# A change to a kernel

A Trainium2 kernel in Tile. Each change is traced through the code before it is run; then its result is given, and at the end why.

## The inputs

From the reference program:

~~~python
D_MODEL = 1024
BATCH = 1
SEQ = 256
DEPTH = 2
HEAD_DIM = 64
ATTN_HEADS_PER_GROUP = 8
DILATED_GROUPS = ((128, 1), (512, 4), (2048, 16))
N_GROUPS = 3
ATTN_QKV_WIDTH = N_GROUPS * ATTN_HEADS_PER_GROUP * HEAD_DIM
ATTN_OUT_WIDTH = ATTN_HEADS_PER_GROUP * HEAD_DIM
ROPE_THETA = 10000.0
BAND_BLOCK = 128
LRU_WIDTH = D_MODEL
LRU_BLOCKS = 16
LRU_BLOCK_DIM = LRU_WIDTH // LRU_BLOCKS
LRU_CONV_WIDTH = 4
LRU_C = 8.0
CONV_WIDTH = D_MODEL
CONV_KERNEL = 31
MLP_HIDDEN = 4 * D_MODEL
N_BRANCHES = 3
N_IN = 3 * ATTN_QKV_WIDTH + 2 * LRU_WIDTH + 2 * CONV_WIDTH + N_BRANCHES * D_MODEL
IN_SPLITS = (ATTN_QKV_WIDTH, 2 * ATTN_QKV_WIDTH, 3 * ATTN_QKV_WIDTH,
             3 * ATTN_QKV_WIDTH + LRU_WIDTH, 3 * ATTN_QKV_WIDTH + 2 * LRU_WIDTH,
             3 * ATTN_QKV_WIDTH + 2 * LRU_WIDTH + 2 * CONV_WIDTH)
EPS = 1e-6
NEG_INF = -1e30
kernel_name = 'hybrid_dilated_attn_rglru_conformer_gated_trunk'
~~~

The reference program's inputs, by name, type and shape:

~~~text
x: float32 [1, 256, 1024]
positions: int32 [1, 256]
norm_mix_pre: float32 [2, 1024]
norm_mix_post: float32 [2, 1024]
norm_mlp_pre: float32 [2, 1024]
norm_mlp_post: float32 [2, 1024]
w_in: float32 [2, 1024, 11776]
w_o_attn: float32 [2, 512, 1024]
lru_conv_w: float32 [2, 4, 1024]
lru_conv_b: float32 [2, 1024]
lru_wa: float32 [2, 16, 64, 64]
lru_ba: float32 [2, 1024]
lru_wx: float32 [2, 16, 64, 64]
lru_bx: float32 [2, 1024]
lru_lambda: float32 [2, 1024]
w_o_lru: float32 [2, 1024, 1024]
conv_dw_w: float32 [2, 31, 1024]
conv_dw_b: float32 [2, 1024]
conv_ln_g: float32 [2, 1024]
conv_ln_b: float32 [2, 1024]
w_o_conv: float32 [2, 1024, 1024]
w_out: float32 [2, 1024, 1024]
w_mlp_up: float32 [2, 1024, 4096]
w_mlp_down: float32 [2, 4096, 1024]
~~~

## The kernel

This version passes the check below.

~~~python
from contextlib import ExitStack
import concourse.bass as bass
import concourse.tile as tile
from concourse import mybir
from concourse._compat import with_exitstack
F32 = mybir.dt.float32
F32R = mybir.dt.float32r
I32 = mybir.dt.int32
AF = mybir.ActivationFunctionType
OP = mybir.AluOpType
P = 128
T = 256
D = 1024
L = 2
H = 8
NTAP = 31
EPS = 1e-6
CHUNK = 2048
HALF = CHUNK // 2
TAP0, BA, BX, LNG, LNB = 0, 248, 256, 264, 272
NHALF = 280
CW, CB, LAM, DWB = 280, 312, 320, 328
NPAR = 336
C_M0, C_M1, C_INV = 0, 384, 1152
NCONST = 1153
TWO_PI_BIG = (25856.0, -120.0, -0.0732421875, 0.0002593994140625, 9.98377799987793e-07,
              -2.7066562324762344e-09)
TWO_PI = (6.283203125, -1.7814338207244873e-05, -3.4824552130885422e-09)
ROUND = 12582912.0
PI = 3.14159250
def chunk_plan():
    q0, k0, v0, lx0, lg0, gl0, br0 = 0, 1536, 3072, 4608, 5632, 6656, 8704
    plan = []
    def ws(name, mat, c0, c1=None):
        plan.append((name, "ws", mat, (c0, c0 + P if c1 is None else c1)))
    def qk(j):
        for g in range(3):
            for nm, base in (("q", q0), ("k", k0)):
                plan.append((f"{nm}{g}{j}", "rope", "w_in", base + g * 512 + j * 256))
    def v():
        for g in range(3):
            for kb in range(2):
                plan.append((f"v{g}{kb}", "as", "w_in", (kb, v0 + g * 512)))
    for i in range(8):
        ws(f"glu{i}", "w_in", gl0 + i * P, gl0 + D + i * P)
        if i % 2 == 1:
            ws(f"lx{i // 2}", "w_in", lx0 + (i // 2) * 256)
    for j in range(4):
        ws(f"lg{j}", "w_in", lg0 + j * 256)
    qk(0)
    for j in range(4):
        ws(f"gb{j}", "w_in", br0 + D + j * 256)
        ws(f"ob{j}", "w_o_lru", j * 256)
    v()
    qk(1)
    for n in ("ga", "gc"):
        for j in range(4):
            ws(f"{n}{j}", "w_in", br0 + (0 if n == "ga" else 2 * D) + j * 256)
    for c in range(2):
        plan.append((f"oa{c}", "oa", "w_o_attn", c * 512))
    for j in range(4):
        ws(f"oc{j}", "w_o_conv", j * 256)
    for c in range(2):
        for kb in range(2):
            plan.append((f"wo{c}{kb}", "as", "w_out", (kb, c * 512)))
    for kb in range(9):
        if kb < 8:
            ws(f"up{2 * kb}", "w_mlp_up", (2 * kb) * 256)
            ws(f"up{2 * kb + 1}", "w_mlp_up", (2 * kb + 1) * 256)
        if kb > 0:
            for c in range(2):
                plan.append((f"dn{kb - 1}{c}", "as", "w_mlp_down", (kb - 1, c * 512)))
    return plan
PLAN = chunk_plan()
NCH = len(PLAN)
CIDX = {p[0]: i for i, p in enumerate(PLAN)}
NSLOT = 28
NRAW = 3
NHI = 4
LATENCY = {"PE": 200, "ACT": 220, "DVE": 260, "POOL": 200, "DMA": 150}
SAME = {"PE": 0, "ACT": 110, "DVE": 60, "POOL": 60, "DMA": 0}
DMA_RATE = 0.36
DMA_DELAY = 2000
class Buf:
    def __init__(self, sch, pool, shape, dt, tag, name):
        self.sch, self.pool, self.shape, self.dt, self.tag, self.name = sch, pool, shape, dt, tag, name
        self.t = None
        self.log = []
        self.left = 0
        self.held = False
    def __getitem__(self, idx):
        if not isinstance(idx, tuple):
            idx = (idx,)
        reg, n = [], 1
        for i, d in enumerate(self.shape):
            e = idx[i] if i < len(idx) else slice(None)
            if isinstance(e, int):
                reg.append((e, e + 1))
            else:
                lo, hi, _ = e.indices(d)
                reg.append((lo, hi))
            if i:
                n *= reg[-1][1] - reg[-1][0]
        return View(self, tuple(reg), n, lambda t: t[idx])
    def all(self):
        return self[tuple(slice(None) for _ in self.shape)]
class View:
    def __init__(self, buf, reg, n, fn):
        self.buf, self.reg, self.n, self.fn = buf, reg, n, fn
    def map(self, f, n=None):
        g = self.fn
        return View(self.buf, self.reg, self.n if n is None else n, lambda t: f(g(t)))
    def f32(self):
        return self.map(lambda a: a.bitcast(F32))
    def ap(self):
        b = self.buf
        if b.t is None:
            b.t = b.pool.tile(list(b.shape), b.dt, tag=b.tag, name=b.name, bufs=b.sch.cap[b.tag])
        return self.fn(b.t)
    @property
    def psum(self):
        return self.buf.tag in ("mm", "tp", "sc")
class Op:
    __slots__ = ("eng", "cost", "fn", "bufs", "preds", "succs", "soft", "npred", "prio", "ready", "table", "idx",
                 "order")
def overlap(a, b):
    return all(x[0] < y[1] and y[0] < x[1] for x, y in zip(a, b))
class Sched:
    def __init__(self):
        self.ops, self.cap = [], {}
    def buf(self, pool, shape, dt, tag, name, cap):
        self.cap[tag] = cap
        return Buf(self, pool, tuple(shape), dt, tag, name)
    def op(self, eng, cost, fn, reads, writes, table=None):
        o = Op()
        o.eng, o.cost, o.fn, o.table, o.idx = eng, cost, fn, table, len(self.ops)
        o.succs, o.soft, o.bufs, o.order = [], [], [], []
        preds = set()
        for v, w in [(v, False) for v in reads] + [(v, True) for v in writes]:
            b = v.buf
            for reg, pw, p in b.log:
                if p is not o and (w or pw) and overlap(reg, v.reg):
                    preds.add(p)
            if b not in o.bufs:
                o.bufs.append(b)
                b.left += 1
        for v, w in [(v, False) for v in reads] + [(v, True) for v in writes]:
            v.buf.log.append((v.reg, w, o))
        o.preds = preds
        for p in preds:
            p.succs.append(o)
        self.ops.append(o)
        return o
    def follow(self, a, b):
        a.order.append(b)
        b.preds = b.preds | {a}
    def before(self, a, b):
        a.soft.append(b)
    def run(self):
        import heapq
        def lat(p, e):
            if p.eng == "DMA":
                return DMA_DELAY
            return SAME[e] if p.eng == e else LATENCY[p.eng]
        indeg = {}
        for o in self.ops:
            indeg[o] = 0
        nxt = {o: [(s, lat(o, s.eng)) for s in o.succs] + [(s, 0) for s in o.order] + [(s, 0) for s in o.soft]
               for o in self.ops}
        for o in self.ops:
            for s, _ in nxt[o]:
                indeg[s] += 1
        topo = [o for o in self.ops if indeg[o] == 0]
        for o in topo:
            for s, _ in nxt[o]:
                indeg[s] -= 1
                if indeg[s] == 0:
                    topo.append(s)
        assert len(topo) == len(self.ops), "cycle"
        for o in reversed(topo):
            o.prio = o.cost + max((q + s.prio for s, q in nxt[o]), default=0)
        engines = ("PE", "ACT", "DVE", "POOL", "DMA")
        ready = {e: [] for e in engines}
        free = {e: 0 for e in engines}
        room = dict(self.cap)
        table = None
        events = []
        for o in self.ops:
            o.npred = len(o.preds)
            o.ready = 0
            if o.npred == 0:
                heapq.heappush(events, (0, o.idx, "r", o))
        emitted, now, left = [], 0, len(self.ops)
        while left:
            while events and events[0][0] <= now:
                _, _, kind, o = heapq.heappop(events)
                if kind == "r":
                    heapq.heappush(ready[o.eng], (-o.prio, o.idx, o))
                elif kind == "f":
                    for b in o.bufs:
                        b.left -= 1
                        if b.left == 0:
                            room[b.tag] += 1
            for e in engines:
                if free[e] > now or not ready[e]:
                    continue
                skipped, pick = [], None
                while ready[e]:
                    item = heapq.heappop(ready[e])
                    o = item[2]
                    need = {}
                    for b in o.bufs:
                        if not b.held:
                            need[b.tag] = need.get(b.tag, 0) + 1
                    if all(room[t] >= k for t, k in need.items()):
                        pick = o
                        break
                    skipped.append(item)
                for item in skipped:
                    heapq.heappush(ready[e], item)
                if pick is None:
                    continue
                o = pick
                for b in o.bufs:
                    if not b.held:
                        b.held = True
                        room[b.tag] -= 1
                cost = o.cost
                if o.table is not None and o.table != table:
                    table = o.table
                    cost += 1280
                free[e] = now + cost
                emitted.append(o)
                left -= 1
                heapq.heappush(events, (now + cost, o.idx, "f", o))
                heapq.heappush(events, (now + cost, o.idx, "w", o))
                for s in o.order:
                    s.npred -= 1
                    s.ready = max(s.ready, now + cost)
                    if s.npred == 0:
                        heapq.heappush(events, (s.ready, s.idx, "r", s))
                for s in o.succs:
                    s.npred -= 1
                    s.ready = max(s.ready, now + cost + lat(o, s.eng))
                    if s.npred == 0:
                        heapq.heappush(events, (s.ready, s.idx, "r", s))
            if not left:
                break
            later = [f for f in free.values() if f > now]
            if events:
                later.append(max(events[0][0], now))
            later = [t for t in later if t > now or (events and events[0][0] <= now)]
            if not later:
                print(sorted(b.name for b in {b for o in self.ops for b in o.bufs} if b.held and b.left and b.tag == "s2"))
            assert later, ("no progress", room, [(e, ready[e][0][2].bufs[-1].name) for e in engines if ready[e]])
            now = min(later)
        self.span = now
        for o in emitted:
            o.fn()
@with_exitstack
def trunk_kernel(ctx: ExitStack, tc: tile.TileContext, x_d, pos_d, w_d, lruw_d, par_d, gain_d, const_d, id_d, out_d):
    nc = tc.nc
    cp = ctx.enter_context(tc.tile_pool(name="cp", bufs=1))
    wp = ctx.enter_context(tc.tile_pool(name="wp", bufs=1))
    sp = ctx.enter_context(tc.tile_pool(name="sp", bufs=1))
    pp = ctx.enter_context(tc.tile_pool(name="pp", bufs=1, space=bass.MemoryType.PSUM))
    S = Sched()
    def keep(name, shape, dt=F32):
        return S.buf(cp, shape, dt, name, name, 1)
    def slot(name, dt=F32, shape=(P, 2, T)):
        return S.buf(sp, shape, dt, "s2", name, NSLOT)
    def mm_ps(name, shape=(P, 2, T)):
        return S.buf(pp, shape, F32, "mm", name, 4)
    def tp_ps(name, shape=(P, 4, P)):
        return S.buf(pp, shape, F32, "tp", name, 2)
    def stat(name):
        return S.buf(sp, (P, 1), F32, "st", name, 32)
    def aps(*xs):
        return sum(isinstance(x, View) for x in xs)
    def val(x):
        return x.ap() if isinstance(x, View) else x
    def views(*xs):
        return [x for x in xs if isinstance(x, View)]
    TABLE = {AF.Exp: "e", AF.Tanh: "e", AF.Sqrt: "q", AF.Sin: "s"}
    def act(out, in_, func, scale=1.0, bias=0.0, accum=None):
        cost = 0.833 * in_.n + (51 if in_.psum else 93) + 93 * aps(scale, bias) + (95 if accum else 0)
        def fn():
            if func is AF.Copy and not isinstance(scale, View) and scale == 1.0:
                nc.scalar.copy(out.ap(), in_.ap())
                return
            kw = {}
            if isinstance(bias, View) or bias != 0.0:
                kw["bias"] = val(bias)
            if accum is not None:
                kw["accum_out"] = accum.ap()
            nc.scalar.activation(out.ap(), in_.ap(), func, scale=val(scale), **kw)
        return S.op("ACT", cost, fn, [in_] + views(scale, bias), [out] + views(accum), TABLE.get(func))
    def tt(out, a, b, op):
        return S.op("DVE", 1.042 * out.n + 68,
                    lambda: nc.vector.tensor_tensor(out=out.ap(), in0=a.ap(), in1=b.ap(), op=op), [a, b], [out])
    def stt(out, a, s, b, op0, op1):
        return S.op("DVE", 1.042 * out.n + 68 + 61 * aps(s),
                    lambda: nc.vector.scalar_tensor_tensor(out=out.ap(), in0=a.ap(), scalar=val(s), in1=b.ap(),
                                                           op0=op0, op1=op1), [a, b] + views(s), [out])
    def ts(out, a, s1, op0, s2=None, op1=None):
        rate = 1.042 if a.psum or out.psum else 0.521
        def fn():
            kw = {} if op1 is None else {"op1": op1}
            nc.vector.tensor_scalar(out=out.ap(), in0=a.ap(), scalar1=val(s1), scalar2=val(s2), op0=op0, **kw)
        return S.op("DVE", rate * out.n + 68 + 61 * aps(s1, s2), fn, [a] + views(s1, s2), [out])
    def recip(out, a):
        return S.op("DVE", 8.3 * out.n + 68, lambda: nc.vector.reciprocal(out=out.ap(), in_=a.ap()), [a], [out])
    def dma(eng, out, in_, nbytes, after=()):
        def fn():
            o = out.ap() if isinstance(out, View) else out
            i = in_.ap() if isinstance(in_, View) else in_
            eng.dma_start(out=o, in_=i)
        return S.op("DMA", max(nbytes / DMA_RATE / 1e3, 350), fn, views(in_), views(out))
    def memset(out, v):
        return S.op("POOL", 60 + 0.5 * out.n, lambda: nc.gpsimd.memset(out.ap(), v), [], [out])
    def matmuls(items):
        cost = 0
        reads, writes, seen = [], [], set()
        for out, lhs, rhs, start, stop in items:
            n = rhs.n
            cost += n * 0.4266 if lhs.buf.dt == F32R else n * 1.69
            for v, l in ((lhs, reads), (rhs, reads), (out, writes)):
                k = (id(v.buf), v.reg, l is writes)
                if k not in seen:
                    seen.add(k)
                    l.append(v)
        def fn():
            for out, lhs, rhs, start, stop in items:
                nc.tensor.matmul(out.ap(), lhsT=lhs.ap(), rhs=rhs.ap(), start=start, stop=stop)
        return S.op("PE", cost, fn, reads, writes)
    def transposes(items):
        def fn():
            for out, a in items:
                nc.tensor.transpose(out.ap(), a.ap(), ident.all().ap())
        return S.op("PE", 109 * len(items), fn, [a for _, a in items] + [ident.all()], [o for o, _ in items])
    last_main = [None]
    def main(items, *more):
        for it in (items,) + more:
            o = matmuls(it)
            if last_main[0] is not None:
                S.follow(last_main[0], o)
            last_main[0] = o
        return o
    def split(hi, lo, src, scale=None):
        if scale is None:
            act(hi, src, AF.Copy)
            tt(lo, src, hi.f32(), OP.subtract)
        else:
            act(hi, src, AF.Copy, scale=scale)
            stt(lo, src, scale, hi.f32(), OP.mult, OP.subtract)
    prepped = {}
    used = [0, 0]
    def weights(l, name):
        c = CIDX[name]
        assert c == used[l], (name, c, used[l])
        used[l] += 1
        nm = f"{name}_{l}"
        raw = S.buf(wp, (P, CHUNK), F32, "raw", f"raw_{nm}", NRAW)
        dma(nc.sync, raw.all(), w_d[l * NCH + c], CHUNK * P * 4)
        out = []
        for s in range(2):
            hi = S.buf(wp, (P, HALF), F32R, "whi", f"whi_{nm}{s}", NHI)
            lo = S.buf(wp, (P, HALF), F32R, "wlo", f"wlo_{nm}{s}", NHI)
            split(hi.all(), lo.all(), raw[:, s * HALF:(s + 1) * HALF])
            out.append((hi, lo))
        return out
    x_sb = keep("x_sb", (P, 2, D))
    ident = keep("ident", (P, P))
    const = keep("const", (P, NCONST))
    par = keep("par", (P, L, NPAR))
    parh = keep("parh", (P, L, NHALF))
    posi = keep("posi", (P, T), I32)
    ones = keep("ones", (P, P))
    nhalf = keep("nhalf", (P, 1))
    epsc = keep("epsc", (P, 1))
    halfpi = keep("halfpi", (P, 1))
    n4sp = keep("n4sp", (P, L, 8))
    p2sp = keep("p2sp", (P, L, 8))
    cosT = keep("cosT", (P, T))
    sinT = keep("sinT", (P, T))
    nsinT = keep("nsinT", (P, T))
    mask = [const[:, C_M0:C_M0 + 384], const[:, C_M1:C_M1 + 768]]
    invf = const[:, C_INV:C_INV + 1]
    def gain_bc(i, name, eng=None):
        g = S.buf(sp, (P, D), F32, "gb", name, 2)
        dma(eng or nc.gpsimd, g.all(), bass.AP(tensor=gain_d.tensor, offset=gain_d.offset + i * D,
                                               ap=[[0, P], [1, D]]), D * P * 4)
        return g
    def rstd_of(ss, name):
        v = stat(f"v_{name}")
        ts(v.all(), ss.all(), 1.0 / D, OP.mult, EPS, OP.add)
        r = stat(f"r_{name}")
        S.op("POOL", 480, lambda: nc.gpsimd.tensor_tensor(out=r.all().ap(), in0=v.all().ap(),
                                                          in1=nhalf.all().ap(), op=OP.pow),
             [v.all(), nhalf.all()], [r.all()])
        return r
    def alloc_h(name):
        hi = [S.buf(sp, (P, 4, T), F32R, "hh", f"hh_{name}_{b}", 2) for b in range(2)]
        lo = [S.buf(sp, (P, 4, T), F32R, "hl", f"hl_{name}_{b}", 2) for b in range(2)]
        return hi, lo
    def sumsq(src, name, scale=1.0):
        s = stat(f"ss_{name}")
        j = slot(f"jk_{name}", shape=(P, 512))
        act(j.all(), src, AF.Square, scale=scale, accum=s.all())
        return s
    def halves_rstd(s2, name):
        sm = stat(f"sm_{name}")
        tt(sm.all(), s2[0].all(), s2[1].all(), OP.add)
        return rstd_of(sm, name)
    def xhalf(t, c):
        return x_sb[:, t, c * 512:(c + 1) * 512]
    def half(g, c):
        return g[:, c * 512:(c + 1) * 512]
    def to_h(t, c, src, h, name):
        ps = tp_ps(f"pt_{name}{t}{c}")
        transposes([(ps[:, k, :], src[:, k * P:(k + 1) * P]) for k in range(4)])
        split(h[0][c][:, :, t * P:(t + 1) * P], h[1][c][:, :, t * P:(t + 1) * P], ps.all())
    def pre_norm(t, gain, h, name):
        r = halves_rstd([sumsq(xhalf(t, c), f"{name}{t}{c}") for c in range(2)], f"{name}{t}")
        for c in range(2):
            xn = slot(f"xn_{name}{t}{c}", shape=(P, 512))
            stt(xn.all(), xhalf(t, c), r.all(), half(gain, c), OP.mult, OP.mult)
            to_h(t, c, xn, h, name)
    def hk(h, k, sl=slice(None)):
        return h[0][k // 4][:, k % 4, sl], h[1][k // 4][:, k % 4, sl]
    def pk(hs, ls, k, sl=slice(None)):
        return hs[k // 2][:, k % 2, sl], ls[k // 2][:, k % 2, sl]
    def gained(acc, gain, c, name, scale=None):
        m = slot(name, shape=(P, 512))
        if scale is None:
            tt(m.all(), acc, half(gain, c), OP.mult)
        else:
            stt(m.all(), acc, scale, half(gain, c), OP.mult, OP.mult)
        return m
    def add_residual(t, c, m, r):
        stt(xhalf(t, c), m.all(), r.all(), xhalf(t, c), OP.mult, OP.add)
    memset(nhalf.all(), -0.5)
    dma(nc.sync, x_sb[:, 0, :], x_d[0:P, :], D * P * 4)
    g_pre0 = gain_bc(0, "g_pre0", nc.sync)
    dma(nc.sync, x_sb[:, 1, :], x_d[P:2 * P, :], D * P * 4)
    dma(nc.gpsimd, posi.all(), bass.AP(tensor=pos_d.tensor, offset=pos_d.offset, ap=[[0, P], [1, T]]), P * T * 4)
    dma(nc.gpsimd, ident.all(), id_d, P * P * 4)
    dma(nc.gpsimd, const.all(), const_d, NCONST * P * 4)
    dma(nc.gpsimd, par.all(), par_d, L * NPAR * P * 4)
    memset(ones.all(), 1.0 / D)
    memset(epsc.all(), EPS)
    memset(halfpi.all(), 1.57079632679)
    h0 = alloc_h("mix0")
    for t in range(2):
        pre_norm(t, g_pre0, h0, "mix0")
    ts(parh.all(), par[:, :, :NHALF], 0.5, OP.mult)
    def softplus():
        lam = par[:, :, LAM:LAM + 8]
        ab, e, d, s, s2, acc = (keep(f"sp_{n}", (P, L, 8)).all() for n in ("ab", "e", "d", "s", "s2", "acc"))
        act(ab, lam, AF.Abs)
        act(e, ab, AF.Exp, scale=-1.0)
        ts(d, e, 2.0, OP.add)
        recip(d, d)
        tt(s, e, d, OP.mult)
        tt(s2, s, s, OP.mult)
        ts(acc, s2, 1.0 / 17, OP.mult, 1.0 / 15, OP.add)
        for k in range(13, 0, -2):
            tt(acc, acc, s2, OP.mult)
            ts(acc, acc, 1.0 / k, OP.add)
        stt(acc, acc, 2.0, s, OP.mult, OP.mult)
        ts(d, lam, -1.0, OP.mult, 0.0, OP.max)
        tt(acc, acc, d, OP.add)
        ts(n4sp.all(), acc, -4.0, OP.mult)
        ts(p2sp.all(), acc, 2.0, OP.mult)
    def rope_tables():
        r, nh, t4, nl, ra = (slot(f"rt_{n}", shape=(P, T)).all() for n in ("r", "nh", "t4", "nl", "ra"))
        S.op("DVE", 340, lambda: nc.vector.tensor_copy(r.ap(), posi.all().ap()), [posi.all()], [r])
        ts(r, r, invf, OP.mult)
        def nround(dst, src, k):
            ts(dst, src, k, OP.mult, ROUND, OP.add)
            ts(dst, dst, ROUND, OP.subtract)
        def sub(dst, n, c):
            stt(dst, n, -c, r, OP.mult, OP.add)
        inv2pi = 0.15915494309189535
        nround(nh, r, inv2pi / 4096.0)
        for c in TWO_PI_BIG[:3]:
            sub(r, nh, c)
        sub(t4, nh, TWO_PI_BIG[3])
        nround(nl, t4, inv2pi)
        sub(r, nl, TWO_PI[0])
        sub(r, nh, TWO_PI_BIG[3])
        sub(r, nl, TWO_PI[1])
        sub(r, nh, TWO_PI_BIG[4])
        sub(r, nl, TWO_PI[2])
        sub(r, nh, TWO_PI_BIG[5])
        nround(nl, r, inv2pi)
        sub(r, nl, TWO_PI[0])
        sub(r, nl, TWO_PI[1])
        ts(r, r, PI, OP.min, -PI, OP.max)
        act(sinT.all(), r, AF.Sin)
        stt(ra, r, -1.0, r, OP.mult, OP.max)
        act(cosT.all(), ra, AF.Sin, scale=-1.0, bias=halfpi.all())
        ts(nsinT.all(), sinT.all(), -1.0, OP.mult)
    rope_tables()
    softplus()
    def ws_items(ps, j, w, rhs, nk=8, pitch=P, off=0):
        hi, lo = w
        a, b = [], []
        for k in range(nk):
            s = slice(k * pitch + off, k * pitch + off + P)
            mh, ml = rhs(k)
            a.append((ps[:, j, :], hi[:, s], mh, k == 0, False))
            a.append((ps[:, j, :], hi[:, s], ml, False, False))
            b.append((ps[:, j, :], lo[:, s], mh, False, k == nk - 1))
        return a, b
    def ws_mm(ps, w, rhs):
        first = last_main[0]
        for j in range(2):
            main(*ws_items(ps, j, w[j], rhs))
    def as_items(accs, w, act_of, k0, kb, kend):
        for t in range(2):
            pass
    for l in range(L):
        if l == 0:
            h = h0
        hr = lambda k, h=h: hk(h, k)
        g_post = gain_bc(4 * l + 1, f"g_post{l}")
        merged = {}
        upad, cacc, taps = {}, {}, {}
        starts = {}
        def gemm(name, w, ps, rhs):
            n0 = len(S.ops)
            ws_mm(ps, w, rhs)
            starts[name] = S.ops[n0]
        def p1(buf, i):
            return buf[:, l, i:i + 1]
        def conv_pair(j):
            u2 = upad[j]
            c2 = slot(f"c{j}_{l}")
            cacc[j] = c2
            ops = []
            for s in range(2):
                i = 2 * j + s
                act(c2[:, s, :], u2[:, s, 30:30 + T], AF.Identity, scale=p1(parh, TAP0 + 240 + i),
                    bias=p1(par, DWB + i))
            for k in range(30):
                for s in range(2):
                    i = 2 * j + s
                    ops.append(stt(c2[:, s, :], u2[:, s, k:k + T], p1(parh, TAP0 + k * 8 + i), c2[:, s, :],
                                   OP.mult, OP.add))
            taps[j] = ops
        def glu(i):
            w = weights(l, f"glu{i}")
            ps = mm_ps(f"glu{i}_{l}")
            gemm(f"glu{i}", w, ps, hr)
            if i % 2 == 0:
                upad[i // 2] = S.buf(sp, (P, 2, 288), F32, "upad", f"upad{i}_{l}", 4)
                memset(upad[i // 2][:, :, 0:30], 0.0)
            u2 = upad[i // 2]
            th = slot(f"gth{i}_{l}", shape=(P, T))
            act(th.all(), ps[:, 1, :], AF.Tanh, scale=0.5)
            stt(u2[:, i % 2, 30:30 + T], th.all(), 1.0, ps[:, 0, :], OP.add, OP.mult)
            if i % 2 == 1:
                conv_pair(i // 2)
        lu, luh, lul, lru = {}, {}, {}, {}
        def lx(j):
            w = weights(l, f"lx{j}")
            ps = mm_ps(f"lx{j}_{l}")
            gemm(f"lx{j}", w, ps, hr)
            xp = S.buf(sp, (P, 2, 260), F32, "xp", f"xp{j}_{l}", 2)
            memset(xp[:, :, 0:3], 0.0)
            act(xp[:, :, 3:3 + T], ps.all(), AF.Copy)
            u = slot(f"lu{j}_{l}")
            for s in range(2):
                i = 2 * j + s
                act(u[:, s, :], ps[:, s, :], AF.Identity, scale=p1(par, CW + 24 + i), bias=p1(par, CB + i))
            for k in range(3):
                for s in range(2):
                    i = 2 * j + s
                    stt(u[:, s, :], xp[:, s, k:k + T], p1(par, CW + k * 8 + i), u[:, s, :], OP.mult, OP.add)
            lu[j] = u
            luh[j] = slot(f"luh{j}_{l}", F32R)
            lul[j] = slot(f"lul{j}_{l}", F32R)
            split(luh[j].all(), lul[j].all(), u.all())
        gel = {}
        def lg(j):
            w = weights(l, f"lg{j}")
            ps = mm_ps(f"lg{j}_{l}")
            gemm(f"lg{j}", w, ps, hr)
            q = slot(f"gq{j}_{l}")
            act(q.all(), ps.all(), AF.Square, scale=0.044715 ** 0.5)
            stt(q.all(), q.all(), 1.0, ps.all(), OP.add, OP.mult)
            act(q.all(), q.all(), AF.Tanh, scale=0.7978845608028654)
            g = slot(f"gel{j}_{l}")
            stt(g.all(), q.all(), 1.0, ps.all(), OP.add, OP.mult)
            gel[j] = g
        yh, yl = {}, {}
        def lru_gates(j):
            raw = slot(f"lwr{j}_{l}", shape=(P, 512))
            hi, lo = slot(f"lwh{j}_{l}", F32R, (P, 512)), slot(f"lwl{j}_{l}", F32R, (P, 512))
            S.follow(starts[f"lx{max(j, 1)}"], dma(nc.gpsimd, raw.all(), lruw_d[4 * l + j], 512 * P * 4))
            split(hi.all(), lo.all(), raw.all())
            if j == 0:
                lru["sq"] = S.buf(sp, (P, 4, 2, T), F32, "sq", f"sq_{l}", 1)
            sq = lru["sq"]
            psr = mm_ps(f"psr{j}_{l}")
            psi = mm_ps(f"psi{j}_{l}")
            for o, ps in ((0, psr), (2, psi)):
                it = []
                for s in range(2):
                    c = (o + s) * P
                    uh, ul = luh[j][:, s, :], lul[j][:, s, :]
                    it += [(ps[:, s, :], hi[:, c:c + P], uh, True, False),
                           (ps[:, s, :], hi[:, c:c + P], ul, False, False),
                           (ps[:, s, :], lo[:, c:c + P], uh, False, True)]
                m = main(it)
                starts[f"lru{j}"] = m
            thr = slot(f"thr{j}_{l}")
            thi = slot(f"thi{j}_{l}")
            a = slot(f"a{j}_{l}")
            for s in range(2):
                i = 2 * j + s
                act(thr[:, s, :], psr[:, s, :], AF.Tanh, scale=0.5, bias=p1(parh, BA + i))
            for s in range(2):
                i = 2 * j + s
                act(thi[:, s, :], psi[:, s, :], AF.Tanh, scale=0.5, bias=p1(parh, BX + i))
            for s in range(2):
                i = 2 * j + s
                act(a[:, s, :], thr[:, s, :], AF.Exp, scale=p1(n4sp, i), bias=p1(n4sp, i))
                act(sq[:, j, s, :], thr[:, s, :], AF.Tanh, scale=p1(p2sp, i), bias=p1(p2sp, i))
            stt(thi.all(), thi.all(), 1.0, lu[j].all(), OP.add, OP.mult)
            stt(thi.all(), a.all(), 1.0, thi.all(), OP.add, OP.mult)
            lru["a", j], lru["b", j] = a, thi
        def lru_scan():
            sq = lru["sq"]
            act(sq.all().map(lambda t: t.rearrange("p a b t -> p (a b t)")),
                sq.all().map(lambda t: t.rearrange("p a b t -> p (a b t)")), AF.Sqrt)
            for j in range(4):
                b = lru["b", j]
                a = lru["a", j]
                tt(b.all(), b.all(), sq[:, j], OP.mult)
                for s in range(2):
                    av, bv = a[:, s, :], b[:, s, :]
                    S.op("DVE", 460, lambda av=av, bv=bv: nc.vector.tensor_tensor_scan(
                        bv.ap(), av.ap(), bv.ap(), 0.0, OP.mult, OP.add), [av, bv], [bv])
                tt(b.all(), b.all(), gel[j].all(), OP.mult)
                yh[j] = slot(f"yh{j}_{l}", F32R)
                yl[j] = slot(f"yl{j}_{l}", F32R)
                split(yh[j].all(), yl[j].all(), b.all(), 0.25)
        vt = {}
        def as_part(acc, xh, xl, hi, lo, k, start, stop):
            s = slice(k * 512, (k + 1) * 512)
            return [(acc.all(), xh, hi[:, s], start, False), (acc.all(), xl, hi[:, s], False, False),
                    (acc.all(), xh, lo[:, s], False, stop)]
        def vproj(g):
            acc = [mm_ps(f"v{g}{t}_{l}", (P, 512)) for t in range(2)]
            for kb in range(2):
                w = weights(l, f"v{g}{kb}")
                for q in range(2):
                    it = []
                    for kk in (4 * kb + 2 * q, 4 * kb + 2 * q + 1):
                        for t in range(2):
                            a, b = hk(h, kk, slice(t * P, (t + 1) * P))
                            it += as_part(acc[t], a, b, w[q][0], w[q][1], kk % 2, kk == 0, kk == 7)
                    m = main(it)
                    starts.setdefault(f"v{g}", m)
            for t in range(2):
                vt[g, t] = slot(f"vt{g}{t}_{l}", shape=(P, 512))
                act(vt[g, t].all(), acc[t].all(), AF.Copy)
        qk = {}
        def rope(nm, g, j):
            w = weights(l, f"{nm}{g}{j}")
            ps = mm_ps(f"{nm}{g}{j}_{l}")
            gemm(f"{nm}{g}{j}", w, ps, hr)
            t1 = slot(f"r1{nm}{g}{j}_{l}")
            t2 = slot(f"r2{nm}{g}{j}_{l}")
            tt(t1.all(), ps.all(), cosT.all().map(lambda a: a[:, None, :].to_broadcast([P, 2, T])), OP.mult)
            tt(t2[:, 0, :], ps[:, 1, :], nsinT.all(), OP.mult)
            tt(t2[:, 1, :], ps[:, 0, :], sinT.all(), OP.mult)
            tt(t1.all(), t1.all(), t2.all(), OP.add)
            qi = 0 if nm == "q" else 1
            for hh in range(4):
                hp = 2 * j + hh // 2
                if (hp, g) not in qk:
                    qk[hp, g] = slot(f"qk{hp}{g}_{l}")
                for ab in range(2):
                    p0 = (hh % 2) * 64 + ab * 32
                    d = qk[hp, g]
                    dv = View(d, ((p0, p0 + 32), (qi, qi + 1), (0, T)), T,
                              lambda t, p0=p0: t[p0:p0 + 32, qi, :])
                    dma(nc.sync if ab else nc.gpsimd, dv, t1[hh * 32:(hh + 1) * 32, ab, :], 32 * T * 4)
        PTt, pvps, oh, ol = {}, {}, {}, {}
        sm = {}
        def scores(hd, t, at):
            hp, r0 = hd // 2, (hd % 2) * 64
            nk = 128 * (t + 1)
            ps = S.buf(pp, (P, 1024), F32, "sc", f"sc{hd}{t}_{l}", 1)
            it = []
            for g in range(3):
                q = qk[hp, g]
                it.append((ps[:, g * nk:(g + 1) * nk], q[r0:r0 + 64, 0, t * P:(t + 1) * P], q[r0:r0 + 64, 1, 0:nk],
                           True, True))
            S.before(matmuls(it), starts[at])
            sb = S.buf(sp, (P, 768), F32, "sm", f"sm{hd}{t}_{l}", 3)
            s = sb[:, :3 * nk]
            mx, nm, ls, rl = (stat(f"{n}{hd}{t}_{l}") for n in ("mx", "nm", "ls", "rl"))
            pv = ps[:, :3 * nk]
            S.op("DVE", 1.042 * 3 * nk + 130, lambda: nc.vector.tensor_tensor_reduce(
                out=s.ap(), in0=pv.ap(), in1=mask[t].ap(), scale=1.0, scalar=-3.0e38, op0=OP.add, op1=OP.max,
                accum_out=mx.all().ap()), [pv, mask[t]], [s, mx.all()])
            S.op("ACT", 150, lambda: nc.scalar.mul(nm.all().ap(), mx.all().ap(), -0.125), [mx.all()], [nm.all()])
            act(s, s, AF.Exp, scale=0.125, bias=nm.all(), accum=ls.all())
            recip(rl.all(), ls.all())
            act(s, s, AF.Copy, scale=rl.all())
            sm[hd, t] = sb
        def p_transposes(hd, t):
            if t == 0:
                PTt[hd] = S.buf(sp, (P, 3, 3, P), F32, "pT", f"pT{hd}_{l}", 2)
            pT = PTt[hd]
            s = sm.pop((hd, t))
            if t == 0:
                ps = tp_ps(f"tpa{hd}_{l}")
                transposes([(ps[:, g, :], s[:, g * P:(g + 1) * P]) for g in range(3)])
                act(pT[:, :, 0, :], ps[:, 0:3, :], AF.Copy)
            else:
                for g0, ng in ((0, 2), (2, 1)):
                    ps = tp_ps(f"tpb{hd}{g0}_{l}")
                    transposes([(ps[:, 2 * g + kt, :], s[:, (2 * (g0 + g) + kt) * P:(2 * (g0 + g) + kt + 1) * P])
                                for g in range(ng) for kt in range(2)])
                    act(pT[:, g0:g0 + ng, 1:3, :],
                        ps[:, 0:2 * ng, :].map(lambda a: a.rearrange("p (g k) c -> p g k c", k=2)), AF.Copy)
        def pv(hd):
            hp, r0 = hd // 2, (hd % 2) * 64
            if hd % 4 == 0:
                pvps[hd // 4] = mm_ps(f"pv{hd}_{l}")
            b = pvps[hd // 4]
            pT = PTt.pop(hd)
            it = []
            c = slice(hd * 64, (hd + 1) * 64)
            for g in range(3):
                it.append((b[r0:r0 + 64, hp % 2, :], vt[g, 0][:, c],
                           pT[:, g, 0:2, :].map(lambda a: a.rearrange("p a b -> p (a b)")), g == 0, False))
                it.append((b[r0:r0 + 64, hp % 2, P:T], vt[g, 1][:, c], pT[:, g, 2, :], False, g == 2))
            matmuls(it)
            if hd % 4 == 3:
                n = hd // 4
                oh[n], ol[n] = slot(f"oh{n}_{l}", F32R), slot(f"ol{n}_{l}", F32R)
                split(oh[n].all(), ol[n].all(), b.all())
        def gate(nm, j):
            w = weights(l, f"{nm}{j}")
            ps = mm_ps(f"{nm}{j}_{l}")
            gemm(f"{nm}{j}", w, ps, hr)
            th = slot(f"th{nm}{j}_{l}")
            act(th.all(), ps.all(), AF.Tanh, scale=0.5)
            return th
        def merge(j, th, ps):
            if j not in merged:
                merged[j] = slot(f"mg{j}_{l}")
                stt(merged[j].all(), th.all(), 1.0, ps.all(), OP.add, OP.mult)
            else:
                stt(th.all(), th.all(), 1.0, ps.all(), OP.add, OP.mult)
                tt(merged[j].all(), merged[j].all(), th.all(), OP.add)
        def branch_out(gn, on, j, src_h, src_l):
            th = gate(gn, j)
            w = weights(l, f"{on}{j}")
            ps = mm_ps(f"{on}{j}_{l}")
            gemm(f"{on}{j}", w, ps, lambda k: pk(src_h, src_l, k))
            merge(j, th, ps)
        zh, zl = {}, {}
        def layer_norm():
            mu = mm_ps(f"mu_{l}", (P, T))
            for i in range(8):
                matmuls([(mu.all(), ones.all(), cacc[i // 2][:, i % 2, :], i == 0, i == 7)])
            mub = mu.all().map(lambda a: a[:, None, :].to_broadcast([P, 2, T]))
            sqs = {}
            for j in range(4):
                tt(cacc[j].all(), cacc[j].all(), mub, OP.subtract)
                sqs[j] = slot(f"csq{j}_{l}")
                act(sqs[j].all(), cacc[j].all(), AF.Square)
            var = mm_ps(f"var_{l}", (P, T))
            for i in range(8):
                matmuls([(var.all(), ones.all(), sqs[i // 2][:, i % 2, :], i == 0, i == 7)])
            sd = slot(f"csd_{l}", shape=(P, T))
            act(sd.all(), var.all(), AF.Sqrt, bias=epsc.all())
            rs = slot(f"crs_{l}", shape=(P, T))
            recip(rs.all(), sd.all())
            rsb = rs.all().map(lambda a: a[:, None, :].to_broadcast([P, 2, T]))
            for j in range(4):
                c = cacc[j]
                tt(c.all(), c.all(), rsb, OP.mult)
                z = slot(f"cz{j}_{l}")
                th = slot(f"cth{j}_{l}")
                for s in range(2):
                    i = 2 * j + s
                    act(z[:, s, :], c[:, s, :], AF.Identity, scale=p1(par, LNG + i), bias=p1(par, LNB + i))
                    act(th[:, s, :], c[:, s, :], AF.Tanh, scale=p1(parh, LNG + i), bias=p1(parh, LNB + i))
                stt(z.all(), th.all(), 1.0, z.all(), OP.add, OP.mult)
                zh[j], zl[j] = slot(f"zh{j}_{l}", F32R), slot(f"zl{j}_{l}", F32R)
                split(zh[j].all(), zl[j].all(), z.all(), 0.5)
        for i in range(8):
            glu(i)
            if i % 2 == 1:
                lx(i // 2)
        lru_gates(0)
        for j in range(4):
            lg(j)
            if j < 3:
                lru_gates(j + 1)
        lru_scan()
        for g in range(3):
            rope("q", g, 0)
            rope("k", g, 0)
        for j in range(4):
            branch_out("gb", "ob", j, yh, yl)
        for g in range(3):
            vproj(g)
        for g in range(3):
            rope("q", g, 1)
            rope("k", g, 1)
        ths = {}
        for n in ("ga", "gc"):
            for j in range(4):
                ths[n, j] = gate(n, j)
        where = ["q01", "k01", "q11", "k11", "q21", "k21", "ga0", "ga0"] + [f"{n}{j}" for n in ("ga", "gc")
                                                                            for j in range(4)]
        n = 0
        for hd in range(H):
            for t in range(2):
                scores(hd, t, where[n])
                n += 1
                p_transposes(hd, t)
            pv(hd)
        layer_norm()
        for j, at in enumerate(CONV_AT):
            for o in taps[j]:
                S.before(o, starts[at])
        mh, ml = {}, {}
        for c in range(2):
            w = weights(l, f"oa{c}")
            for j in (2 * c, 2 * c + 1):
                ps = mm_ps(f"oa{j}_{l}")
                for s in range(2):
                    main(*ws_items(ps, s, w[j % 2], lambda k: pk(oh, ol, k), 4, 256, s * P))
                merge(j, ths["ga", j], ps)
        for j in range(4):
            w = weights(l, f"oc{j}")
            ps = mm_ps(f"oc{j}_{l}")
            gemm(f"oc{j}", w, ps, lambda k: pk(zh, zl, k))
            merge(j, ths["gc", j], ps)
            mh[j], ml[j] = slot(f"mh{j}_{l}", F32R), slot(f"ml{j}_{l}", F32R)
            split(mh[j].all(), ml[j].all(), merged[j].all(), 0.5)
        g_mpre = gain_bc(4 * l + 2, f"g_mpre{l}")
        g12 = [slot(f"g12_{l}{c}", shape=(P, 512)) for c in range(2)]
        xg = {(t, c): slot(f"xg{t}{c}_{l}", shape=(P, 512)) for t in range(2) for c in range(2)}
        for c in range(2):
            S.follow(starts["oc1"], tt(g12[c].all(), half(g_post, c), half(g_mpre, c), OP.mult))
            for t in range(2):
                S.follow(starts["oc1"], tt(xg[t, c].all(), xhalf(t, c), half(g_mpre, c), OP.mult))
        def as_gemm(acc, w, src, k0, kend, ts_=(0, 1)):
            for q in range(2):
                it = []
                for kk in (k0 + 2 * q, k0 + 2 * q + 1):
                    for t in ts_:
                        a, b = src(kk, slice(t * P, (t + 1) * P))
                        it += as_part(acc[t], a, b, w[q][0], w[q][1], kk % 2, kk == 0, kk == kend)
                main(it)
        acc = {(t, c): mm_ps(f"wo{t}{c}_{l}", (P, 512)) for t in range(2) for c in range(2)}
        msrc = lambda k, sl: pk(mh, ml, k, sl)
        for kb in range(2):
            as_gemm([acc[0, 0], acc[1, 0]], weights(l, f"wo0{kb}"), msrc, 4 * kb, 7)
        w0 = weights(l, "wo10")
        w1 = weights(l, "wo11")
        h = alloc_h(f"mlp{l}")
        rs = {}
        for t in range(2):
            a1 = {t: acc[t, 1]}
            as_gemm(a1, w0, msrc, 0, 7, (t,))
            as_gemm(a1, w1, msrc, 4, 7, (t,))
        for t in range(2):
            nm = f"pm{l}{t}"
            s2, mg, mgg = [], [], []
            for c in range(2):
                s2.append(sumsq(acc[t, c].all(), f"{nm}{c}"))
                m = slot(f"mgg_{nm}{c}", shape=(P, 512))
                tt(m.all(), acc[t, c].all(), g12[c].all(), OP.mult)
                mgg.append(m)
            r = halves_rstd(s2, nm)
            for c in range(2):
                stt(mgg[c].all(), mgg[c].all(), r.all(), xg[t, c].all(), OP.mult, OP.add)
                to_h(t, c, mgg[c], h, f"mlp{l}")
            for c in range(2):
                mg.append(gained(acc[t, c].all(), g_post, c, f"mg_{nm}{c}"))
            for c in range(2):
                add_residual(t, c, mg[c], r)
            r2 = halves_rstd([sumsq(xhalf(t, c), f"x{nm}{c}") for c in range(2)], f"x{nm}")
            rs[t] = stat(f"rs{nm}")
            tt(rs[t].all(), r2.all(), r2.all(), OP.mult)
        hr = lambda k, h=h: hk(h, k)
        g_mpost = gain_bc(4 * l + 3, f"g_mpost{l}")
        if l + 1 < L:
            g_npre = gain_bc(4 * (l + 1), f"g_npre{l}")
        uh, ul = {}, {}
        usrc = lambda k, sl: pk(uh, ul, k, sl)
        def up(i):
            w = weights(l, f"up{i}")
            ps = tp_ps(f"up{i}_{l}", (P, 2, T))
            gemm(f"up{i}", w, ps, hr)
            r = slot(f"ur{i}_{l}")
            act(r.all(), ps.all(), AF.Relu)
            tt(r.all(), r.all(), r.all(), OP.mult)
            uh[i], ul[i] = slot(f"uh{i}_{l}", F32R), slot(f"ul{i}_{l}", F32R)
            split(uh[i].all(), ul[i].all(), r.all())
        for kb in range(8):
            up(2 * kb)
            up(2 * kb + 1)
            if kb == 0:
                continue
            if kb == 1:
                acc = {(t, c): mm_ps(f"dn{t}{c}_{l}", (P, 512)) for t in range(2) for c in range(2)}
            for c in range(2):
                as_gemm([acc[0, c], acc[1, c]], weights(l, f"dn{kb - 1}{c}"), usrc, 4 * (kb - 1), 31)
        w0 = weights(l, "dn70")
        w1 = weights(l, "dn71")
        if l + 1 < L:
            h = alloc_h(f"mix{l + 1}")
        for t in range(2):
            as_gemm({t: acc[t, 0]}, w0, usrc, 28, 31, (t,))
            as_gemm({t: acc[t, 1]}, w1, usrc, 28, 31, (t,))
        for t in range(2):
            nm = f"pd{l}{t}"
            s2, mg = [], []
            for c in range(2):
                s2.append(sumsq(acc[t, c].all(), f"{nm}{c}", rs[t].all()))
                mg.append(gained(acc[t, c].all(), g_mpost, c, f"mg_{nm}{c}", rs[t].all()))
            r = halves_rstd(s2, nm)
            for c in range(2):
                add_residual(t, c, mg[c], r)
                if l + 1 == L:
                    dma(nc.sync, out_d[t * P:(t + 1) * P, c * 512:(c + 1) * 512], xhalf(t, c), P * 2048)
            if l + 1 < L:
                pre_norm(t, g_npre, h, f"mix{l + 1}")
    with tc.manual_schedule():
        S.run()
CONV_AT = ("gb0", "v0", "q01", "ga2")
def kernel(**inputs):
    import numpy as np
    import concourse.bacc as bacc
    from concourse.bass_utils import run_bass_kernel_spmd
    f32 = np.float32
    a = {k: np.asarray(v) for k, v in inputs.items()}
    wst = np.zeros((L * NCH, P, CHUNK), f32)
    for l in range(L):
        for c, (name, kind, mat, arg) in enumerate(PLAN):
            dst = wst[l * NCH + c]
            if kind == "ws":
                d4 = dst.reshape(P, 2, 8, P)
                for j in range(2):
                    c0 = arg[j] if len(arg) == 2 else arg[0]
                    d4[:, j] = a[mat][l][:, c0:c0 + P].reshape(8, P, P).transpose(1, 0, 2)
            elif kind == "rope":
                blk = a[mat][l][:, arg:arg + 256].reshape(8, P, 4, 2, 32)
                dst.reshape(P, 2, 8, 4, 32)[...] = blk.transpose(1, 3, 0, 2, 4)
            elif kind == "oa":
                blk = a[mat][l][:, arg:arg + 512].reshape(4, P, 2, 256)
                dst.reshape(P, 2, 4, 256)[...] = blk.transpose(1, 2, 0, 3)
            elif kind == "as":
                kb, c0 = arg
                blk = a[mat][l][kb * 512:(kb + 1) * 512, c0:c0 + 512].reshape(4, P, 512)
                dst.reshape(P, 4, 512)[...] = blk.transpose(1, 0, 2)
    lruw = np.zeros((L, 4, P, 2, 2, P), f32)
    for l in range(L):
        for i in range(8):
            for o, m in ((0, "lru_wa"), (1, "lru_wx")):
                for b in range(2):
                    e = slice(b * 64, (b + 1) * 64)
                    lruw[l, i // 2, e, o, i % 2, e] = a[m][l][2 * i + b]
    par = np.zeros((P, L, NPAR), f32)
    def put(off, arr, n=1):
        par[:, :, off:off + 8 * n] = arr.reshape(L, n * 8, P).transpose(2, 0, 1)
    put(TAP0, a["conv_dw_w"], NTAP)
    put(BA, a["lru_ba"])
    put(BX, a["lru_bx"])
    put(LNG, a["conv_ln_g"])
    put(LNB, a["conv_ln_b"])
    put(CW, a["lru_conv_w"], 4)
    put(CB, a["lru_conv_b"])
    put(LAM, a["lru_lambda"])
    put(DWB, a["conv_dw_b"])
    gains = np.stack([a[n][l] for l in range(L)
                      for n in ("norm_mix_pre", "norm_mix_post", "norm_mlp_pre", "norm_mlp_post")])
    const = np.zeros((P, NCONST), f32)
    tt = np.arange(T)[:, None]
    ss = np.arange(T)[None, :]
    dist = tt - ss
    ok = [(dist >= 0) & (dist <= 128), (dist >= 0) & (dist % 4 == 0), (dist >= 0) & (dist % 16 == 0)]
    for g in range(3):
        m = np.where(ok[g], 0.0, -1e30).astype(f32)
        const[:, C_M0 + g * P:C_M0 + (g + 1) * P] = m[:P, :P]
        const[:, C_M1 + g * T:C_M1 + (g + 1) * T] = m[P:, :]
    const[:, C_INV] = (10000.0 ** (-np.arange(32) / 32.0)).astype(f32)[np.arange(P) % 32]
    arrays = {
        "x_in": np.ascontiguousarray(a["x"].reshape(T, D)),
        "pos_in": np.ascontiguousarray(a["positions"].reshape(1, T)),
        "w_in_stream": wst,
        "lruw_in": lruw.reshape(L * 4, P, 512),
        "par_in": par.reshape(P, L * NPAR),
        "gain_in": np.ascontiguousarray(gains),
        "const_in": const,
        "id_in": np.eye(P, dtype=f32),
    }
    nc = bacc.Bacc("TRN2", target_bir_lowering=False, num_devices=1)
    aps = {n: nc.dram_tensor(n, v.shape, mybir.dt.from_np(v.dtype), kind="ExternalInput").ap()
           for n, v in arrays.items()}
    out = nc.dram_tensor("out", (T, D), F32, kind="ExternalOutput").ap()
    with tile.TileContext(nc) as tc:
        trunk_kernel(tc, aps["x_in"], aps["pos_in"], aps["w_in_stream"], aps["lruw_in"],
                     aps["par_in"].rearrange("p (l n) -> p l n", l=L), aps["gain_in"], aps["const_in"],
                     aps["id_in"], out)
    r = run_bass_kernel_spmd(nc, [arrays], core_ids=[0])
    return r.results[0]["out"].reshape(1, T, D)
~~~

## The check

Each version is built for the chip and then run in the instruction-level simulator with its race detector on. The run must end, and the outputs must be finite and agree with the reference within bounds. A version can fail by a data race, a semaphore race, a deadlock, NaN or inf, wrong values, a read of memory that it has not written, or a refusal by the build. The simulator fills memory that was never written with NaN and refuses most reads of bytes that still belong to an earlier tile. Tile gives a tile its slot at its first write; tiles of one tag take their slots in the order in which the code first writes them, while other ready work may be reordered; a deadlock over slots is found when the kernel is built.

## Change 1, to the kernel above

~~~diff
--- before.py
+++ after.py
@@ -81,6 +81,7 @@
 SAME = {"PE": 0, "ACT": 110, "DVE": 60, "POOL": 60, "DMA": 0}
 DMA_RATE = 0.36
 DMA_DELAY = 2000
+RINGS = ("mm", "tp", "sc", "raw", "whi", "wlo", "upad", "xp", "sm", "pT")
 class Buf:
     def __init__(self, sch, pool, shape, dt, tag, name):
         self.sch, self.pool, self.shape, self.dt, self.tag, self.name = sch, pool, shape, dt, tag, name
@@ -88,6 +89,7 @@
         self.log = []
         self.left = 0
         self.held = False
+        self.uses = []
     def __getitem__(self, idx):
         if not isinstance(idx, tuple):
             idx = (idx,)
@@ -127,10 +129,13 @@
     return all(x[0] < y[1] and y[0] < x[1] for x, y in zip(a, b))
 class Sched:
     def __init__(self):
-        self.ops, self.cap = [], {}
-    def buf(self, pool, shape, dt, tag, name, cap):
+        self.ops, self.cap, self.rings = [], {}, {}
+    def buf(self, pool, shape, dt, tag, name, cap, ring=True):
         self.cap[tag] = cap
-        return Buf(self, pool, tuple(shape), dt, tag, name)
+        b = Buf(self, pool, tuple(shape), dt, tag, name)
+        if ring:
+            self.rings.setdefault(tag, []).append(b)
+        return b
     def op(self, eng, cost, fn, reads, writes, table=None):
         o = Op()
         o.eng, o.cost, o.fn, o.table, o.idx = eng, cost, fn, table, len(self.ops)
@@ -144,6 +149,7 @@
             if b not in o.bufs:
                 o.bufs.append(b)
                 b.left += 1
+                b.uses.append(o)
         for v, w in [(v, False) for v in reads] + [(v, True) for v in writes]:
             v.buf.log.append((v.reg, w, o))
         o.preds = preds
@@ -152,8 +158,9 @@
         self.ops.append(o)
         return o
     def follow(self, a, b):
-        a.order.append(b)
-        b.preds = b.preds | {a}
+        if a not in b.preds:
+            a.order.append(b)
+            b.preds.add(a)
     def before(self, a, b):
         a.soft.append(b)
     def run(self):
@@ -162,6 +169,11 @@
             if p.eng == "DMA":
                 return DMA_DELAY
             return SAME[e] if p.eng == e else LATENCY[p.eng]
+        for tag in RINGS:
+            ring, c = self.rings[tag], self.cap[tag]
+            for i in range(len(ring) - c):
+                for o in ring[i].uses:
+                    o.soft.append(ring[i + c].uses[0])
         indeg = {}
         for o in self.ops:
             indeg[o] = 0
@@ -269,8 +281,8 @@
         return S.buf(cp, shape, dt, name, name, 1)
     def slot(name, dt=F32, shape=(P, 2, T)):
         return S.buf(sp, shape, dt, "s2", name, NSLOT)
-    def mm_ps(name, shape=(P, 2, T)):
-        return S.buf(pp, shape, F32, "mm", name, 4)
+    def mm_ps(name, shape=(P, 2, T), ring=True):
+        return S.buf(pp, shape, F32, "mm", name, 4, ring)
     def tp_ps(name, shape=(P, 4, P)):
         return S.buf(pp, shape, F32, "tp", name, 2)
     def stat(name):
@@ -732,7 +744,7 @@
         def pv(hd):
             hp, r0 = hd // 2, (hd % 2) * 64
             if hd % 4 == 0:
-                pvps[hd // 4] = mm_ps(f"pv{hd}_{l}")
+                pvps[hd // 4] = mm_ps(f"pv{hd}_{l}", ring=False)
             b = pvps[hd // 4]
             pT = PTt.pop(hd)
             it = []
@@ -768,7 +780,7 @@
             merge(j, th, ps)
         zh, zl = {}, {}
         def layer_norm():
-            mu = mm_ps(f"mu_{l}", (P, T))
+            mu = mm_ps(f"mu_{l}", (P, T), False)
             for i in range(8):
                 matmuls([(mu.all(), ones.all(), cacc[i // 2][:, i % 2, :], i == 0, i == 7)])
             mub = mu.all().map(lambda a: a[:, None, :].to_broadcast([P, 2, T]))
@@ -777,7 +789,7 @@
                 tt(cacc[j].all(), cacc[j].all(), mub, OP.subtract)
                 sqs[j] = slot(f"csq{j}_{l}")
                 act(sqs[j].all(), cacc[j].all(), AF.Square)
-            var = mm_ps(f"var_{l}", (P, T))
+            var = mm_ps(f"var_{l}", (P, T), False)
             for i in range(8):
                 matmuls([(var.all(), ones.all(), sqs[i // 2][:, i % 2, :], i == 0, i == 7)])
             sd = slot(f"csd_{l}", shape=(P, T))
~~~

### Trace

1. The diff, hunk by hunk.
- `RINGS`: a new tuple of ten tags.
- `Buf.__init__`: adds the list `uses`.
- `Sched.__init__` and `buf`: add the dict `rings` and the flag `ring`; each buffer with `ring=True` is appended under its tag in creation order.
- `Sched.op`: records every op that touches a buffer in `b.uses`.
- `follow`: adds the order edge only if `a` is not already a predecessor of `b`.
- `run`: for each ring tag, adds soft edges from every use of `ring[i]` to the first use of `ring[i + c]`, with `c` the tag's cap.
- `mm_ps`: passes `ring` on; tag "mm", cap 4.
- `pv`, `layer_norm`: `pv0`, `pv4`, `mu`, `var` leave the ring list and keep tag "mm".
No instruction, shape, cap or operand changes.

2. `follow`. In the old code, when `a` was already a data predecessor, `npred = len(o.preds)` counted it once while both `a.order` and `a.succs` decremented it. `b` could then become ready early or be pushed twice. Now `a` decrements once, through `succs`. `o.preds` is a set built per op, so `add` touches only that op. The count is now exact.

3. What do soft edges do? They enter `nxt`, hence `indeg`, `topo` and `prio`. They do not enter `npred`. They matter in two ways: `assert len(topo) == len(self.ops), "cycle"`, and the emitted order.

4. Lookup. All ten tags are created with `ring=True` at least once, "mm" through `glu`. Every `ring[i + c]` has a use: each accumulator, raw, split, `sm` and `pT` buffer is written. `uses[0]` exists.

5. Which edges point backwards in code order? Data edges and `main` follows point forward. The backward ones are:
- `S.before(matmuls(it), starts[at])` in `scores`;
- the taps before `CONV_AT`;
- a ring edge whose use of `ring[i]` is created after the first use of `ring[i + c]`.
A cycle needs one of these.

6. whi/wlo, cap 4, two per chunk: the uses of chunk n point to the split of chunk n+2.
- `wo10`, `wo11`: both are created, then used; their uses point to the splits of `up0` and `up1`, which come later. Uses of `wo01` precede the `wo11` split.
- `dn70`, `dn71`: the same pattern towards `glu0`, `glu1` of layer 1.
- raw, cap 3: the splits of chunk n point to the DMA of chunk n+3.
All of these run forward.

7. mm, cap 4. Ring order: glu0, glu1, lx0, …, lx3, psr0, psi0, lg0, …, ob3, six v accumulators, q01…k21, ga0…gc3, oa0…oa3, oc0…oc3, four wo, four dn.
- Readers of glu, lx, lg, psr, rope, gate and merge tiles are created inside the function that creates the tile.
- The four wo accumulators are last read by `gained` before the dn ones are first used at kb == 1.
- wo accumulators are first used in the order (0,0), (1,0), (0,1), (1,1), all after the oc merges.
No mm ring edge points backwards.

8. tp (cap 2), sc (1), sm (3), pT (2), upad (4), xp (2). The uses of `sm[hd, t]` end in `p_transposes` right after it. The uses of `pT{hd}` end in `pv(hd)`, before `pT{hd+2}`. The upad ring links layer 0 taps to layer 1 memsets. The readers of `xp{j}` are inside `lx(j)`. These edges are forward in code order, but they join the attention ops, which the backward score edges tie to main gemms.

9. Can a score reach back to itself? `where` gives n=0..7: q01, k01, q11, k11, q21, k21, ga0, ga0, and n=8..15: ga0…gc3. A cycle needs a path from `starts[where[n]]` to score n.
- Score n depends on `qk[hp, g]`, on the uses of `sc` n−1, and through sm, tp, pT and `pv` on earlier heads only.
- Heads 0–3 (n ≤ 7) read hp 0 and 1, written by the j=0 ropes. `pv` reads `vt`, written before q01. The tp ring leads back to `to_h`. None of these descends from q01 or later.
- Heads 4–7 (n ≥ 8) read hp 2 and 3 from ropes q01…k21, all before ga0 in the main chain.
- The ring edge from q21's readers to ga0 runs forward. Nothing from ga0 onward feeds a score.
No cycle passes through the scores.

10. Why `ring=False`? In the ring, `pv0` would follow gc0, so gc0's `Tanh` would point to `pv(0)`, then via pT to head 2, the tp and sm rings, later scores and ga1, which closes a loop. With the flag off, `pv` has only data, pT and `vt` predecessors. `mu` and `var` follow the taps and feed `oc`.

11. Taps point to gb0, v0, q01, ga2. Their ancestors are glu readers and `parh`, all earlier than gb0. The graph stays acyclic, so the assertion holds.

12. Can the list scheduler stall? An op is picked only if `room[t] >= k`. The risk is that all slots of a tag are held while their users need one more.
- whi: slots could be taken out of order. Priority now falls strictly along ring edges, because `prio` of a use exceeds `prio` of the first use four buffers later. Older chunks are therefore preferred more strongly than before.
- mm: `pv0` or `pv4` is held across four heads, and `mu` is held until the last conv pair is done. `mu` can start after `cacc[0]` and needs taps of pair 3, which need only glu6 and glu7. With `pv` and `mu` both held, two slots remain, enough for one gemm or the `vproj` pair. `oa` needs `oh`, which releases `pv`; the wo group of four starts only after `merged`, when `mu`, `var` and `pv` are free.
- s2, 28 slots: the peak depends on the simulated timing and cannot be formed by hand. This stays open.

13. Is the emitted order safe? Every op is emitted after all its preds, now with exact counts. A buffer takes a slot only after an "f" event freed one, so the last user of the old tile is already emitted. `b.pool.tile(..., bufs=cap)` is created at first emission. How Tile picks among freed slots under `manual_schedule` is not printed. Semaphores come from Tile's access tracking, not from `Sched`.

14. PSUM groups under a new order. Each mm tile of (2, 256) or 512 fp32 columns is one 2 KiB bank. The Trainium skill, "PSUM — Partial Sum Buffer", states that a start flag clears the written-bits of the whole bank on the quadrants written. In `ws_mm`, group 0 ends before group 1 starts, by the `main` chain. Each `pv(hd)` is one op with its whole group inside. The `mu` items write the same region and are chained in order. No reordering interleaves two open groups in a bank.

15. Weighing. The change alters priorities and removes a double decrement; no cycle was found and no access is new. The riskiest place is the "cycle" assertion around the score edges, closed by `mm_ps(f"pv{hd}_{l}", ring=False)`. The remaining risk is a "no progress" stop on s2 or mm under the new order, which is possible but not shown. The version is expected to pass.

Verdict before the run: it passes the check (chance of passing: 72 in 100).

### Result

The version passed the check.

## Why change 1 passed

A near version read memory that it had not written, or went out of bounds:

~~~text
RuntimeError: Attempt to read data for sbuf tensor wlo_ob3_01_2452 (id: 305) accessed memory that's potentially conflicting with
  - wlo_ob2_01_2212 (line 120, id: 289)
~~~

From that version to this one:

~~~diff
--- before.py
+++ after.py
@@ -159,6 +159,7 @@
         return o
     def follow(self, a, b):
-        a.order.append(b)
-        b.preds = b.preds | {a}
+        if a not in b.preds:
+            a.order.append(b)
+            b.preds.add(a)
     def before(self, a, b):
         a.soft.append(b)
~~~

The weak place is `S.follow(last_main[0], o)` in `main`. `ws_items` returns two item lists, `a` and `b`; `main` makes one op of each, and both write `ps[:, j, :]`, so `a` is already in `b.preds`. Only `b` reads `lo[:, s]`.

The deciding rule comes from the code: `o.npred = len(o.preds)` counts `a` once, so `a` may decrement it once. In the near version `b` stood in both `a.order` and `a.succs`. For `ob3`, once `a` is emitted, `b` can still lack two predecessors: `a` and the `tt(lo, ...)` of `split`. Two decrements give 0, so `b` can be emitted before that `tt`.

The message fits. `wlo_ob3_01` is half 1 of chunk `ob3`, layer 0. From `wlo_ob2_01` the tag runs through two `gb3` halves and `ob3` half 0 to `ob3` half 1: four later, equal to `NHI`. The read met bytes still owned by that earlier tile. The reader is likely `b`; the message does not name it.

`if a not in b.preds:` restores the count, so `b` waits for its `wlo` write under any priorities.

The original kernel has the unguarded `follow` too. No edge protected it; likely its priorities emitted each `lo` split in time, and the ring edges shifted that order.

On a chip. No chip run of this version is shown, and a pass in the simulator leaves that open.

The trace in hindsight. Steps 2 and 13 decided it, though neither tied the double decrement to the `wlo` read, and step 15 named the "cycle" assertion as riskiest instead of `follow`.

Step 2, "or be pushed twice": `npred` only falls, so it equals 0 at most once; the fault is early readiness.

Step 5 lists "the taps before `CONV_AT`" as backward: `conv_pair` creates the taps during `glu`, before gb0, v0, q01 and ga2, so these edges point forward.

Step 9, "from q21's readers to ga0": in the order q01, k01, q11, k11, q21, k21, ga0, four back from ga0 is q11; q21 points to ga2.

The result settles step 12's doubt: no stall on s2 or mm at build. Step 13 left Tile's slot choice unprinted. The loop of step 10 is not run.

To carry over. When a change alters the priorities of a kernel's own list scheduler, check that every predecessor counted once in `npred` is decremented exactly once, above all where an order edge duplicates a data edge.
